# A change to a kernel

A Trainium2 kernel in raw Bass. Each change is traced through the code before it is run; then its result is given, and at the end why.

## The inputs

From the reference program:

~~~python
D_MODEL = 1024
BATCH = 1
SEQ = 256
DEPTH = 2
POOL_WINDOWS = (2, 4, 8, 16)
POOL_WIDTH = 512
POOL_GROUP = POOL_WIDTH // len(POOL_WINDOWS)
N_HEADS = 8
HEAD_DIM = 64
ATTN_WIDTH = N_HEADS * HEAD_DIM
MOBA_BLOCK = 256
MOBA_TOP_K = 3
Q_CHUNK = 64
ROPE_THETA = 10000.0
N_BRANCH = 2
IN_WIDTH = POOL_WIDTH + 3 * ATTN_WIDTH + N_BRANCH * D_MODEL
D_FF = 2816
EPS = 1e-6
NEG = -1e30
GRID_W = 64
NA_HEADS = 8
NA_HEAD_DIM = 64
NA_WIN_ROWS = 8
NA_WIN_COLS = 16
NA_W = NA_HEADS * NA_HEAD_DIM
RET_HEADS = 4
RET_QK_DIM = 128
RET_V_DIM = 256
RET_CHUNK = 128
RET_QK_W = RET_HEADS * RET_QK_DIM
RET_V_W = RET_HEADS * RET_V_DIM
ROPE_BASE = 10000.0
IN_SIZES = (NA_W, NA_W, NA_W, RET_QK_W, RET_QK_W, RET_V_W, RET_V_W, D_MODEL, D_MODEL)
IN_SPLITS = tuple(int(s) for s in np.cumsum(IN_SIZES)[:-1])
D_IN = int(sum(IN_SIZES))
CONV_W = 3
PLE_DIM = 256
LN_EPS = 1e-5
GN_EPS = 1e-6
DEEPNORM_ALPHA = (2.0 * DEPTH) ** 0.25
DEEPNORM_BETA = (8.0 * DEPTH) ** -0.25
def setup_inputs(seed=0):
    out = dict(first_inputs(seed))
    for name, value in second_inputs(seed + 1).items():
        if name != "x":
            out[name + "_2"] = value
    return out
def setup_inputs(seed=0):
    import zlib
    import numpy as np
    out = dict(_drawn_inputs(seed))
    spreads = {}
    factors = {'q_norm': 4.513,
     'k_norm': 4.336,
     'na_rpb_2': 59.161,
     'ret_decay_f_2': 24.512,
     'ret_decay_b_2': 24.624,
     'w_branch_a_2': 2.713,
     'conv_b_2': 8.0}
    for name, (base, spread) in spreads.items():
        noise = np.random.default_rng([zlib.crc32(name.encode()), seed]).standard_normal(out[name].shape)
        drawn = base * np.exp(spread * noise) if base else spread * noise
        out[name] = __import__('jax').numpy.asarray(drawn.astype(out[name].dtype))
    for name, factor in factors.items():
        out[name] = (out[name] * factor).astype(out[name].dtype)
    return out
~~~

## The kernel

This version passes the check below. Parts that the changes do not touch are left out, as marked.

~~~python
from contextlib import ExitStack
import numpy as np
import concourse.bass as bass
from concourse import mybir
F32 = mybir.dt.float32
F32R = mybir.dt.float32r
ACT = mybir.ActivationFunctionType
ALU = mybir.AluOpType
AX_X = mybir.AxisListType.X
P = 128
T = 256
D = 1024
DT = D // P
TT = T // P
DEPTH = 2
D_FF = 2816
PAIRS = D_FF // T
HEADS, HEAD_DIM = 8, 64
HALVES = HEADS // 2
WINDOWS = (2, 4, 8, 16)
POOL_EDGE = max(WINDOWS)
RET_HEADS, RET_QK, RET_V = 4, 128, 256
GRID_W, NA_ROWS, NA_COLS = 64, 8, 16
# ... lines 24 to 37 left out
MIX2 = 42
# ... lines 39 to 42 left out
C_FFN1, C_MIX, C_FFN2, C_GATE, C_SCALE, C_Q, C_K = 0, 8, 16, 24, 40, 44, 45
COLS1 = 46
FT = 2 * D_FF // P
# ... lines 46 to 58 left out
    def __init__(self, sem, hybrid, second=0, setup=0, between=0):
        self.sem = sem
        self.per = (hybrid, second)
        self.before = (setup, setup + DEPTH * hybrid + between)
# ... lines 63 to 65 left out
    def at(self, signal, n):
        return self.layer * signal.per[self.kind] + (signal.before[self.kind] + n)
# ... lines 68 to 78 left out
def hybrid_and_neighbourhood_kernel(nc, xT, stream, cols1, cols2, pool_w, pT, rpb, consts, out):
    ctx = ExitStack()
    with ctx:
# ... lines 82 to 85 left out
        def signal(name, hybrid, second=0, setup=0, between=0):
            return Signal(sem(name), hybrid, second, setup, between)
# ... lines 88 to 91 left out
        in_hi = sb("in_hi", [P, DT, T], F32R)
        in_lo = sb("in_lo", [P, DT, T], F32R)
        att_hi = sb("att_hi", [P, HALVES, T], F32R)
        att_lo = sb("att_lo", [P, HALVES, T], F32R)
        br_hi = sb("br_hi", [P, DT, T], F32R)
        br_lo = sb("br_lo", [P, DT, T], F32R)
# ... lines 98 to 104 left out
        cur = sb("cur", [P, COLS2])
# ... lines 106 to 117 left out
        group = sb("group", [P, 2, TT, 12])
        soft = sb("soft", [P, 2, TT, T])
# ... lines 120 to 123 left out
        area2 = sb("area2", [P, DT, T])
        area3 = sb("area3", [P, DT, T])
        area4 = sb("area4", [P, HEADS * ROW_STEPS * GRID_W])
        area5 = sb("area5", [P, DT, T])
        work = area0
# ... lines 129 to 137 stand in the diff
        u = area4[:, 0:4 * T].rearrange("p (g t) -> p g t", g=4)
        sums = [area4[:, (1 + b) * 4 * T:(2 + b) * 4 * T].rearrange("p (g t) -> p g t", g=4) for b in (0, 1)]
        pool_both = area5[:, 0:4, :].rearrange("p a t -> p (a t)")
        pool_cur = area5[:, 4:6, :].rearrange("p a t -> p (a t)")
        qk_sq = area3[:, 0:4, :].rearrange("p (b a) t -> p b (a t)", b=2)
        silu_g = area4[:, 0:DT * T].rearrange("p (f t) -> p f t", f=DT)
        ret_qk = area2
        ret_v = area3[:, :, :].rearrange("p f t -> p (f t)").rearrange("p (a n) -> p a n", a=TT)
        ret_turn = ret_v[:, :, 3 * T:4 * T]
# ... lines 147 to 152 stand in the diff
        def flat(ap):
            return ap.rearrange("p a t -> p (a t)")
        ident = konst[:, K_IDENT:K_IDENT + P]
        mean_of = konst[:, K_MEAN:K_MEAN + P]
# ... lines 157 to 174 left out
        out_done = sem("out_done")
# ... lines 176 to 180 left out
        xg_ready = signal("xg_ready", 3 * DT, setup=DT)
# ... lines 182 to 194 left out
        gate_taps = signal("gate_taps", 0, PAIRS)
# ... lines 196 to 198 left out
        up_taps = signal("up_taps", 0, PAIRS)
# ... lines 200 to 203 left out
        mix_evac = signal("mix_evac", 16, 32)
        branch_evac = signal("branch_evac", 2, 6)
# ... lines 206 to 219 left out
        pool_in = sem("pool_in")
# ... lines 221 to 227 stand in the diff
        merged_hi = signal("merged_hi", 4, 4)
# ... lines 229 to 240 left out
        xs_hi = signal("xs_hi", 0, 2 * DT, between=DT)
        xs_ready = signal("xs_ready", 0, 2 * DT, between=DT)
# ... lines 243 to 253 left out
        ret_var = signal("ret_var", 0, RET_HEADS)
        ret_rstd = signal("ret_rstd", 0, RET_HEADS)
        ret_o = signal("ret_o", 0, RET_HEADS)
        ret_turned = signal("ret_turned", 0, RET_HEADS)
        ret_y = signal("ret_y", 0, RET_HEADS)
        ret_hi = signal("ret_hi", 0, RET_HEADS)
        ret_ready = signal("ret_ready", 0, RET_HEADS)
        ple_split_hi = signal("ple_split_hi", 0, 1)
        ple_split = signal("ple_split", 0, 1)
# ... lines 263 to 268 stand in the diff
        var_ready = signal("var_ready", 0, 2)
# ... lines 270 to 273 left out
        x_new = signal("x_new", 0, 2 * DT)
        block = ctx.enter_context(nc.Block())
        @block.sync
        def _(sp):
            sp.dma_start(col1[:, :, :].rearrange("p l c -> p (l c)"), cols1).then_inc(col1_in, 16)
            for j in range(HALVES):
                sp.dma_start(flat(x[:, 2 * j:2 * j + 2, :]), xT[:, j * 2 * T:(j + 1) * 2 * T]).then_inc(x_in[j], 16)
            for s in range(SLOTS):
                sp.dma_start(raw[:, s, :], stream[s]).then_inc(raw_full[s], 16)
                if s == 0:
                    sp.dma_start(konst[:, 0:K_COS1], consts[:, 0:K_COS1]).then_inc(matrices_in, 16)
            sp.dma_start(konst[:, K_COS1:CONSTS], consts[:, K_COS1:CONSTS]).then_inc(konst_in, 16)
            sp.dma_start(col2[:, :, :].rearrange("p l c -> p (l c)"), cols2).then_inc(col2_in, 16)
            with sp.Fori(1, STREAM // SLOTS) as n:
                for s in range(SLOTS):
# ... lines 289 to 297 stand in the diff
            pool.memset(eps5, LN_EPS).then_inc(small_set, 1)
# ... lines 299 to 305 left out
            def power(out, base):
                return pool.tensor_tensor(out, base, minus_half.unsqueeze(1).broadcast_to([P, *base.shape[1:]])
                                          if len(base.shape) > 2 else minus_half.broadcast_to([P, TT]), ALU.pow)
            def rest(out, whole, upper):
                return pool.tensor_tensor(out, whole, upper.bitcast(F32), ALU.subtract)
            def norm(here, n):
                pool.wait_ge(ms_ready.sem, here.at(ms_ready, n + 1))
                power(rs[:, :], ms[:, :]).then_inc(rs_ready.sem, 1)
                for k in range(DT):
                    pool.wait_ge(xn_hi.sem, here.at(xn_hi, DT * n + k + 1))
                    rest(in_lo[:, k, :], work_of[n][:, k, :], in_hi[:, k, :]).then_inc(xn_ready.sem, 1)
            def merged_lower(here, merged, upper, lower):
                for j in range(HALVES):
                    pool.wait_ge(merged_hi.sem, here.at(merged_hi, j + 1))
# ... lines 320 to 325 stand in the diff
                    pool.wait_ge(xs_hi.sem, here.at(xs_hi, DT * n + k + 1))
                    rest(br_lo[:, k, :], x[:, k, :], br_hi[:, k, :]).then_inc(xs_ready.sem, 1)
            def sum_squares(here, n):
                first = work_of[n][:, 0:2, :]
                for j in range(1, HALVES):
# ... lines 331 to 333 left out
                    pool.tensor_tensor(first, first, work_of[n][:, 2 * j:2 * j + 2, :], ALU.add).then_inc(sq_sum.sem, 1)
# ... lines 335 to 378 left out
            pool.wait_ge(pool_y.sem, DEPTH)
            load_tables(0, 1)
            with pool.Fori(0, DEPTH) as layer:
                here = Place(1, layer)
                pool.wait_ge(xs_ready.sem, here.at(xs_ready, 0))
                pool.wait_ge(cur_ready.sem, here.at(cur_ready, 1))
                for h in range(RET_HEADS):
                    pool.tensor_tensor(decays[:, h, :], later, cur[:, C_LF + h:C_LF + h + 1].broadcast_to([P, TT * T]),
                                       ALU.mult).then_inc(dist_step.sem, 1)
                    pool.tensor_tensor(backward[:, h, :], earlier, cur[:, C_LB + h:C_LB + h + 1].broadcast_to([P, TT * T]),
                                       ALU.mult).then_inc(dist_step.sem, 1)
                pool.wait_ge(dist_step.sem, here.at(dist_step, 2 * RET_HEADS))
# ... lines 391 to 403 stand in the diff
                    load_tables(nc.s_assert_within(layer + 1, 1, DEPTH - 1, skip_runtime_bounds_check_because="the If bounds it"),
# ... lines 405 to 407 left out
        def _(act):
            def split_hi(s, uses):
                act.wait_ge(raw_full[s], (uses + 1) * 16)
                act.activation(w_hi[:, s, :], raw[:, s, :], ACT.Copy).then_inc(hi_ready[s], 1)
            def chunk_done(here, c, turn=0):
                act.wait_ge(w_used[c % SLOTS], here.uses(c, turn) + 1)
            def split_after(here, c, turn=0):
                split_hi(c % SLOTS, here.uses(c, turn) + 1)
# ... lines 416 to 436 left out
            def ffn(here, c0, f):
                final = c0 + FFN_CHUNKS - 1
                def step(kind, i, c, turn):
                    if c != final:
                        chunk_done(here, c, turn)
                    if c == c0:
                        norm_mean(here, 2 * f)
                        act.activation(glu_a, banks[4][:, :, :], ACT.Copy).then_inc(gate_out.sem, 1)
                        split_after(here, c, turn)
                        act.wait_ge(gate_scaled.sem, here.at(gate_scaled, 2 * f + 1))
                        act.activation(glu_a, glu_a, ACT.Silu).then_inc(gate_act.sem, 1)
                        norm_upper(here, 2 * f)
                        return
                    if kind == "A":
                        act.activation(glu_a, banks[4][:, :, :], ACT.Silu).then_inc(gate_act.sem, 1)
                    if c == c0 + 1:
                        hidden_upper(here, f * PAIRS)
                    if c == final - 2:
                        hidden_upper(here, f * PAIRS + PAIRS - 1, att_hi)
                    if kind == "D" and c < final - 1:
                        hidden_upper(here, i + (f * PAIRS + 1))
                    if c != final:
                        split_after(here, c, turn)
                ffn_walk(act, c0, step)
            def softmax_exp(here, h, keys, scale):
                act.wait_ge(nmax_ready.sem, here.at(nmax_ready, h + 1))
                b = h % 2
                for a in range(TT):
                    part = soft[:, b, a, 0:keys[a]]
# ... lines 466 to 475 left out
            def attention_out(here, j):
                act.wait_ge(pv_done.sem, here.at(pv_done, 2 * j + 2))
                act.activation(att_hi[:, j, :], banks[7][:, j % 2, :], ACT.Copy).then_inc(att_hi_ready.sem, 1)
# ... lines 479 to 486 left out
            with act.Fori(0, DEPTH) as layer:
                here = Place(0, layer)
                split_hi(2, here.uses(2))
# ... lines 490 to 501 stand in the diff
                    bank = banks[4 + m % 2]
                    if m == 0:
                        norm_mean(here, 1)
                    if m < 4:
                        col = C_Q if m < 2 else C_K
                        act.activation(qk[:, 2 * m:2 * m + 2, :], bank[:, :, :], ACT.Copy, scale=cur[:, col:col + 1]
                                       ).then_inc(mix_evac.sem, 1)
                        if m >= 2:
                            act.wait_ge(qk_ms.sem, here.at(qk_ms, m - 1))
                        act.activation(qk_sq[:, m % 2, :], flat(bank[:, :, :]), ACT.Square).then_inc(qk_sq_ready.sem, 1)
                    elif m < 6:
                        act.activation(v_tok[:, :, (m - 4) * T:(m - 3) * T], bank[:, :, :], ACT.Copy
# ... lines 514 to 521 stand in the diff
                    if 1 <= m < 5:
                        p = m - 1
                        act.wait_ge(qk_ms.sem, here.at(qk_ms, m))
                        for a in range(TT):
                            at = a * 2 * HEADS + 4 * p
                            e = act.activation(qk_var[:, a, 4 * p:4 * p + 4], banks[0][:, 0, at:at + 4], ACT.Identity,
                                               bias=floor[:, a:a + 1] if p < 2 else eps6, scale=float(HEAD_DIM) if p < 2 else 1.0)
                        e.then_inc(qk_var_ready.sem, 1)
                    if m == 10:
                        act.wait_ge(pool_y.sem, here.at(pool_y, 1))
                        for g in range(4):
                            act.activation(br_hi[:, g, :], banks[g // 2][:, g % 2, :], ACT.Copy,
                                           scale=cur[:, C_SCALE + g:C_SCALE + g + 1]).then_inc(pool_hi.sem, 1)
                    if 0 <= m - 8 < HEADS:
                        weights_out(here, m - 8, CAUSAL_KEYS)
                    if m >= 10 and m % 2 == 0 and (m - 10) // 2 < HALVES:
# ... lines 538 to 547 stand in the diff
                    if m >= 20:
# ... lines 549 to 557 stand in the diff
                        if m == 4:
                            act.wait_ge(k_spread.sem, here.at(k_spread, 1))
                        act.activation(k_cols[:, :, :].rearrange("p a (h d) -> p a h d", d=HEAD_DIM),
                                       qk_rs[:, :, 4 * p:4 * p + 4].unsqueeze(3).broadcast_to([P, TT, 4, HEAD_DIM]), ACT.Copy
# ... lines 562 to 573 left out
            with act.Fori(0, DEPTH) as layer:
# ... lines 575 to 577 left out
                def layer_norm(n, col_b, spare=lambda: None):
# ... lines 579 to 581 left out
                    for k in range(DT):
# ... lines 583 to 585 left out
                        act.activation(br_hi[:, k, :], work[:, k, :], ACT.Identity,
                                       bias=cur[:, col_b + k:col_b + k + 1]).then_inc(xs_hi.sem, 1)
# ... lines 588 to 591 left out
                for m in range(MIX2):
                    chunk_done(here, m)
                    bank = banks[4 + m % 2]
# ... lines 595 to 618 left out
                    elif m >= 38:
# ... lines 620 to 622 left out
                        act.activation(ple_gate[:, j % 2, :], flat(bank[:, :, :]), ACT.Sigmoid).then_inc(mix_evac.sem, 1)
# ... lines 624 to 630 left out
                        attention_out(here, (m - 8) // 2)
                    if 0 <= m - 5 < HEADS:
# ... lines 633 to 640 stand in the diff
                    if 28 <= m < 31:
                        split_after(here, m)
                        merged_upper(here, merged2, br_hi, m - 28)
                    elif m == 31:
                        merged_upper(here, merged2, br_hi, m - 28)
# ... lines 646 to 649 left out
                    elif m == 36:
                        def ple_first():
                            for a in range(2):
                                e = act.activation(ple_out[:, 2 * a:2 * a + 2, :], banks[4 + a][:, :, :], ACT.Copy)
                            e.then_inc(mix_evac.sem, 1)
                            split_after(here, m)
                        layer_norm(0, C_B1, ple_first)
                    elif m == 37:
                        for a in range(2):
# ... lines 659 to 665 stand in the diff
                    if c < CHUNKS[1] - 2:
                        chunk_done(here, c, turn)
                    if kind == "A":
                        for a in range(2):
                            mid = cur[:, bass.ds(i * 2 + (C_TAP + FT + a), 1)]
                            add = cur[:, bass.ds(i * 2 + (C_CONVB + a), 1)]
                            e = act.activation(glu_a[:, a, :], banks[4][:, a, :], ACT.Identity, bias=add, scale=mid)
                        e.then_inc(gate_act.sem, 1)
                    if kind == "B":
                        for a in range(2):
                            mid = cur[:, bass.ds(i * 2 + (C_TAP + FT + FT // 2 + a), 1)]
                            add = cur[:, bass.ds(i * 2 + (C_CONVB + FT // 2 + a), 1)]
# ... lines 678 to 698 left out
        def _(dve):
# ... lines 700 to 705 left out
            def split_after(here, c, turn=0):
                split_lo(c % SLOTS, here.uses(c, turn) + 1)
            def rest(out, whole, upper):
                return dve.tensor_tensor(out, whole, upper.bitcast(F32), ALU.subtract)
# ... lines 710 to 724 left out
            def ffn(here, c0, f, gains, n_next, next_gains):
                final = c0 + FFN_CHUNKS - 1
                def step(kind, i, c, turn):
                    if c != final:
                        chunk_done(here, c, turn)
                    if c == c0:
                        factor = rstd_norm.unsqueeze(1).broadcast_to([P, 2, T])
                        norm_factor(here, 2 * f)
                        dve.wait_ge(gate_out.sem, here.at(gate_out, f + 1))
                        dve.tensor_tensor(glu_a, glu_a, factor, ALU.mult).then_inc(gate_scaled.sem, 1)
                        norm(here, 2 * f, gains)
                        dve.wait_ge(gate_act.sem, here.at(gate_act, f * PAIRS + 1))
                        dve.tensor_tensor(glu_a, glu_a, factor, ALU.mult).then_inc(gate_scaled.sem, 1)
                        split_after(here, c, turn)
                        return
                    if kind == "B":
                        if c == c0 + 1:
                            dve.wait_ge(gate_scaled.sem, here.at(gate_scaled, 2 * f + 2))
                        else:
                            dve.wait_ge(gate_act.sem, here.at(gate_act, i + (f * PAIRS + 1)))
                            dve.wait_ge(hid_ready.sem, here.at(hid_ready, i + f * PAIRS))
                        dve.tensor_tensor(hidden, glu_a, banks[5][:, :, :], ALU.mult).then_inc(prod_ready.sem, 1)
                    if c == c0 + 1:
                        hidden_lower(here, f * PAIRS)
                    if c == final - 2:
                        hidden_lower(here, f * PAIRS + PAIRS - 1, att_hi, att_lo)
                    if kind == "D" and c < final - 1:
                        hidden_lower(here, i + (f * PAIRS + 1))
                    if c < final - 1:
                        split_after(here, c, turn)
                    elif c == final:
                        for j in range(HALVES):
                            if j < HALVES - 1:
                                dve.wait_ge(acc_done.sem, here.at(acc_done, f * (HALVES - 1) + j + 1))
                            else:
                                chunk_done(here, c)
                            two = x[:, 2 * j:2 * j + 2, :]
                            dve.scalar_tensor_tensor(out=two, in0=banks[j][:, :, :], scalar=0.5, in1=two, op0=ALU.mult,
                                                     op1=ALU.add).then_inc(x_ready.sem, 1)
                            if j >= 1:
                                xg_lower(here, n_next, next_gains, [j - 1])
                        xg_lower(here, n_next, next_gains, [HALVES - 1])
                        split_after(here, c - 1)
                ffn_walk(dve, c0, step)
# ... lines 769 to 795 left out
            def attention_lower(here, j):
                dve.wait_ge(att_hi_ready.sem, here.at(att_hi_ready, j + 1))
                rest(att_lo[:, j, :], banks[7][:, j % 2, :], att_hi[:, j, :]).then_inc(att_ready.sem, 1)
            def turn_pairs(here, n, two, turned, cos, sin, bank):
                dve.wait_ge(qk_rot.sem, here.at(qk_rot, n + 1))
                dve.tensor_tensor(turned[:, :, :], bank[:, :, :], table(sin), ALU.mult).then_inc(qk_sin.sem, 1)
                dve.tensor_tensor(two, two, table(cos), ALU.mult).then_inc(qk_cos.sem, 1)
# ... lines 803 to 808 stand in the diff
            dve.wait_ge(col1_in, 16)
            next_gains(0)
            dve.wait_ge(gain_ready.sem, 1)
            for j in range(HALVES):
                dve.wait_ge(x_in[j], 16)
                dve.sem_inc(x_ready.sem, 1)
# ... lines 815 to 817 left out
            with dve.Fori(0, DEPTH) as layer:
# ... lines 819 to 827 left out
                for m in range(MIX1):
# ... lines 829 to 842 left out
                    if m in (4, 5):
# ... lines 844 to 846 left out
                        dve.tensor_tensor(two, two, banks[p][:, :, :], ALU.mult).then_inc(k_normed.sem, 1)
                    if m == 10:
                        dve.wait_ge(pool_hi.sem, here.at(pool_hi, 4))
                        for g in range(4):
                            e = dve.scalar_tensor_tensor(out=br_lo[:, g, :], in0=banks[g // 2][:, g % 2, :],
# ... lines 852 to 871 stand in the diff
                            if j == 2:
# ... lines 873 to 880 stand in the diff
                                              ).then_inc(merged_ready.sem, 1)
                    if m >= 20:
                        j = m - 20
                        two = x[:, 2 * j:2 * j + 2, :]
                        dve.tensor_tensor(two, two, banks[j][:, :, :], ALU.add).then_inc(x_ready.sem, 1)
                        if j >= 1:
                            xg_lower(here, 2, cur[:, C_FFN2:C_FFN2 + DT], [j - 1])
                    if 0 < m < MIX1 - 2:
                        split_after(here, c)
                xg_lower(here, 2, cur[:, C_FFN2:C_FFN2 + DT], [HALVES - 1])
# ... lines 891 to 899 stand in the diff
            dve.tensor_scalar(steps[3], last, 0.0, None, ALU.min).then_inc(decay_step, 1)
            dve.wait_ge(decay_step, 1)
            dve.tensor_tensor(last[:, :, 0:RET_HEADS], steps[3][:, :, 0:RET_HEADS], steps[2][:, :, 0:RET_HEADS],
# ... lines 903 to 906 left out
            with dve.Fori(0, DEPTH) as layer:
                here = Place(1, layer)
                dve.wait_ge(xs_hi.sem, here.at(xs_hi, 0))
# ... lines 910 to 922 left out
                for m in range(MIX2):
# ... lines 924 to 936 left out
                    if 0 <= m - 15 < RET_HEADS:
# ... lines 938 to 942 left out
                        dve.scalar_tensor_tensor(out=flat(softT[:, h % 2, :, :]), in0=flat(banks[2 + h % 2][:, :, :]),
                                                 scalar=RET_QK ** -0.5, in1=decays[:, h, :], op0=ALU.mult, op1=ALU.mult
                                                 ).then_inc(ret_p.sem, 1)
# ... lines 946 to 956 stand in the diff
                        dve.wait_ge(ret_pv.sem, here.at(ret_pv, h + 1))
                        for a in range(TT):
                            e = dve.bn_stats(group[:, b, a, 0:6], banks[b][:, a, :])
# ... lines 960 to 982 left out
                    if 28 <= m < 32:
                        j = m - 28
                        f = 2 * j
                        part = gates2[:, f:f + 2, :]
# ... lines 987 to 1069 left out
        def _(pe):
# ... lines 1071 to 1112 left out
            def spread(out, cols):
                for a in range(TT):
                    e = pe.matmul(out[:, a * P:(a + 1) * P], cols(a), ident, start=True, stop=True, skip_group_check=True)
# ... lines 1116 to 1122 stand in the diff
                        at = k * D + t * P
                        e = product(acc[t], w_hi[:, s, at:at + P], w_lo[:, s, at:at + P], att_hi[:, k, :],
# ... lines 1125 to 1141 stand in the diff
                        if kind == "A":
                            pe.wait_ge(read_gate.sem, here.at(read_gate, i + f * PAIRS))
                        elif c != c0 + 1:
                            pe.wait_ge(read_up.sem, here.at(read_up, i + f * PAIRS))
                        features(c, two(banks[4 if kind == "A" else 5]), hi, lo, DT)
                ffn_walk(pe, c0, step)
# ... lines 1148 to 1182 left out
            with pe.Fori(0, DEPTH) as layer:
# ... lines 1184 to 1213 left out
                for m in range(MIX1):
# ... lines 1215 to 1240 stand in the diff
                    elif m == 20:
                        features(c, two(banks[m - 20]), in_hi, in_lo, DT, k_first=lambda k: pe.wait_ge(
# ... lines 1243 to 1286 left out
                        weigh_values(here, m - 9, CAUSAL_KEYS)
# ... lines 1288 to 1299 stand in the diff
                        for a in range(TT):
                            e = pe.matmul(banks[7][:, 0, a:a + 1], work[:, f, a * P:(a + 1) * P], mean_of[:, 0:1],
                                          start=f == 0 and a == 0, stop=f == DT - 1, skip_group_check=True)
                    e.then_inc(var_ready.sem, 1)
                def ln_factor(n):
                    pe.wait_ge(ln_rs.sem, here.at(ln_rs, n + 1))
# ... lines 1306 to 1311 stand in the diff
                    bank = banks[4 + m % 2]
                    take(here, m)
                    if 2 <= m < 22:
                        pe.wait_ge(mix_evac.sem, here.at(mix_evac, m - 1))
                    elif m == 22:
                        pe.wait_ge(ret_ready.sem, here.at(ret_ready, RET_HEADS))
                    elif m in (24, 25):
                        pe.wait_ge(mix_evac.sem, here.at(mix_evac, m - 3))
                    elif m == 28:
                        pe.wait_ge(branch_evac.sem, here.at(branch_evac, 1))
# ... lines 1322 to 1341 left out
                    elif 28 <= m < 32:
                        features(m, two(banks[m % 2]), in_hi, in_lo, DT)
# ... lines 1344 to 1353 stand in the diff
                        if m == 36:
# ... lines 1355 to 1395 left out
                    if 0 <= m - 18 < RET_HEADS:
                        h = m - 18
                        pe.wait_ge(ret_o.sem, here.at(ret_o, h + 1))
                        if h >= 1:
                            pe.wait_ge(ret_y.sem, here.at(ret_y, h))
                        for f in range(2):
                            for a in range(TT):
                                e = pe.transpose(banks[6][:, f, a * P:(a + 1) * P], soft[:, h % 2, a, f * P:(f + 1) * P], ident)
                        e.then_inc(ret_turned.sem, 1)
                def up_start(c):
                    if c == MIX2:
# ... lines 1407 to 1413 stand in the diff
def _constants():
# ... lines 1415 to 1438 left out
    col = p % GRID_W
# ... lines 1440 to 1446 left out
def _tile(w, rows, cols):
    part = w[rows, cols]
# ... lines 1449 to 1454 left out
        at = i * T + (D_FF if kind == "B" else 0)
# ... lines 1456 to 1460 left out
def _columns(w, n, first=0):
    return [_tile(w, slice(None), slice(first + i * T, first + (i + 1) * T)) for i in range(n)]
def _stream(a):
    chunks = []
# ... lines 1465 to 1473 stand in the diff
    for l in range(DEPTH):
        w = a["w_in_2"][l]
        chunks += _columns(w, 22)
        chunks += [_tile(a["w_branch_a_2"][l], slice(None), slice(i * wide, (i + 1) * wide)) for i in range(2)]
# ... lines 1478 to 1527 left out
~~~

## The check

Each version is built for the chip and then run in the instruction-level simulator with its race detector on. The run must end, and the outputs must be finite and agree with the reference within bounds. A version can fail by a data race, a semaphore race, a deadlock, NaN or inf, wrong values, a read of memory that it has not written, or a refusal by the build. The simulator fills memory that was never written with NaN and refuses most reads of bytes that still belong to an earlier tile.

## Change 1, to the kernel above

~~~diff
--- before.py
+++ after.py
@@ -129,9 +129,9 @@
         work_of = (area0, area2, area0, area0)
         qk = area0
         v_tok = area1
-        gates1 = area2
+        gates1 = (area2, area3)
         gates2 = area0
-        merged1, merged2 = area3, area2
+        merged1, merged2 = area2, area2
         glu_a = area2[:, 0:2, :]
         glu_b = area2[:, 2:4, :]
         hidden = area2[:, 4:6, :]
@@ -147,6 +147,7 @@
         ple_out = area3
         ple_gate = area1
         backward = area3[:, :, :].rearrange("p (h m) t -> p h (m t)", h=RET_HEADS)
+        z_pairs = area5[:, 0:2, :]
         decays = area5[:, :, :].rearrange("p (h m) t -> p h (m t)", h=RET_HEADS)
         banks = [ctx.enter_context(nc.psum_tensor(f"bank{b}", [P, 2, T], F32)) for b in range(8)]
         rstd_norm, rstd_ln = banks[6][:, 1, :], banks[7][:, 1, :]
@@ -221,7 +222,7 @@
         pool_y = signal("pool_y", 1)
         pool_hi = signal("pool_hi", 4)
         pool_ready = signal("pool_ready", 1)
-        sig_ready = signal("sig_ready", 1)
+        sig_ready = signal("sig_ready", 2)
         attn_pair = signal("attn_pair", 1)
         part_ready = signal("part_ready", 4, 8)
         merged_ready = signal("merged_ready", 4, 4)
@@ -263,6 +264,7 @@
         ple_mul = signal("ple_mul", 0, 4)
         base_ready = signal("base_ready", 0, 4)
         z_ready = signal("z_ready", 0, 2 * HALVES)
+        z_sum = signal("z_sum", 0, 4)
         mu_ready = signal("mu_ready", 0, 2)
         c_ready = signal("c_ready", 0, 2 * DT)
         c_sq = signal("c_sq", 0, 2 * DT)
@@ -289,9 +291,10 @@
                     sp.wait_ge(lo_ready[s], n)
                     sp.dma_start(raw[:, s, :], stream[bass.ds(n * SLOTS + s, 1)].rearrange("a p n -> (a p) n")
                                  ).then_inc(raw_full[s], 16)
-            sp.wait_ge(x_new.sem, DEPTH * 2 * DT)
-            sp.dma_start(out, flat(x[:, :, :])).then_inc(out_done, 16)
-            sp.wait_ge(out_done, 16)
+            for j in range(HALVES):
+                sp.wait_ge(x_new.sem, (2 * DEPTH - 1) * DT + 2 * j + 2)
+                sp.dma_start(out[:, j * 2 * T:(j + 1) * 2 * T], flat(x[:, 2 * j:2 * j + 2, :])).then_inc(out_done, 16)
+            sp.wait_ge(out_done, HALVES * 16)
         @block.gpsimd
         def _(pool):
             pool.memset(eps6, EPS).then_inc(small_set, 1)
@@ -320,6 +323,12 @@
                     rest(lower[:, 2 * j:2 * j + 2, :], merged[:, 2 * j:2 * j + 2, :], upper[:, 2 * j:2 * j + 2, :]
                          ).then_inc(merged_lo.sem, 1)
             def layer_norm(here, n):
+                for j in (1, 2):
+                    pool.wait_ge(z_ready.sem, here.at(z_ready, HALVES * n + j + 1))
+                    if j == 2:
+                        pool.wait_ge(z_sum.sem, here.at(z_sum, 2 * n + 1))
+                    pool.tensor_tensor(z_pairs, x[:, 0:2, :] if j == 1 else z_pairs, x[:, 2 * j:2 * j + 2, :], ALU.add
+                                       ).then_inc(z_sum.sem, 1)
                 pool.wait_ge(ln_var.sem, here.at(ln_var, n + 1))
                 power(rs[:, :], ms[:, :]).then_inc(ln_rs.sem, 1)
                 for k in range(DT):
@@ -391,13 +400,20 @@
                 for h in range(RET_HEADS):
                     pool.tensor_tensor(decays[:, h, :], decays[:, h, :], backward[:, h, :], ALU.add
                                        ).then_inc(dist_ready.sem, 1)
-                for h in range(RET_HEADS):
-                    pool.wait_ge(ret_var.sem, here.at(ret_var, h + 1))
-                    power(group[:, h % 2, :, 11:12], group[:, h % 2, :, 10:11]).then_inc(ret_rstd.sem, 1)
+                for n in range(RET_HEADS + 2):
+                    if n < RET_HEADS:
+                        h = n
+                        pool.wait_ge(ret_var.sem, here.at(ret_var, h + 1))
+                        power(group[:, h % 2, :, 11:12], group[:, h % 2, :, 10:11]).then_inc(ret_rstd.sem, 1)
+                    if n >= 2:
+                        h = n - 2
+                        pool.wait_ge(ret_hi.sem, here.at(ret_hi, h + 1))
+                        rest(in_lo[:, 2 * h:2 * h + 2, :], silu_g[:, 2 * h:2 * h + 2, :], in_hi[:, 2 * h:2 * h + 2, :]
+                             ).then_inc(ret_ready.sem, 1)
                 pool.wait_ge(ple_split_hi.sem, here.at(ple_split_hi, 1))
                 rest(ple_lo[:, :, :], ple_in[:, :, :], ple_hi[:, :, :]).then_inc(ple_split.sem, 1)
                 merged_lower(here, merged2, br_hi, br_lo)
-                pool.wait_ge(ret_y.sem, here.at(ret_y, RET_HEADS))
+                pool.wait_ge(ret_ready.sem, here.at(ret_ready, RET_HEADS))
                 pool.wait_ge(ple_split.sem, here.at(ple_split, 1))
                 layer_norm(here, 0)
                 with pool.If(layer < DEPTH - 1):
@@ -490,12 +506,6 @@
                 ffn(here, 0, 0)
                 norm_input(here, 1, cur[:, C_MIX:C_MIX + DT], range(HALVES))
                 split_hi(2, here.uses(FFN_CHUNKS + 2))
-                def gate_leaves(j, branch, bank, func):
-                    for a in range(2):
-                        f = 2 * j + a
-                        col = C_GATE + DT * branch + f
-                        e = act.activation(gates1[:, f, :], bank[:, a, :], func, bias=cur[:, col:col + 1])
-                    e.then_inc(mix_evac.sem, 1)
                 for m in range(MIX1):
                     c = FFN_CHUNKS + m
                     chunk_done(here, c)
@@ -514,8 +524,13 @@
                                        ).then_inc(mix_evac.sem, 1)
                     elif m < 8:
                         act.activation(u[:, 2 * (m - 6):2 * (m - 5), :], bank[:, :, :], ACT.Copy).then_inc(mix_evac.sem, 1)
-                    elif m < 12:
-                        gate_leaves(m - 8, 0, bank, ACT.Identity)
+                    elif m < 16:
+                        branch, j = (m - 8) // HALVES, (m - 8) % HALVES
+                        for a in range(2):
+                            f = 2 * j + a
+                            col = C_GATE + DT * branch + f
+                            e = act.activation(gates1[branch][:, f, :], bank[:, a, :], ACT.Identity, bias=cur[:, col:col + 1])
+                        e.then_inc(mix_evac.sem, 1)
                     if m == 0:
                         split_after(here, c)
                         norm_upper(here, 1)
@@ -538,10 +553,6 @@
                         attention_out(here, (m - 10) // 2)
                     if 0 <= m - 7 < HEADS:
                         softmax_exp(here, m - 7, CAUSAL_KEYS, lambda a: qk_rs[:, a, m - 7:m - 6])
-                    if 14 <= m < 18:
-                        if m == 14:
-                            act.wait_ge(branch_evac.sem, here.at(branch_evac, 2))
-                        gate_leaves(m - 14, 1, bank, ACT.Sigmoid)
                     if m == 18:
                         for j in range(HALVES):
                             merged_upper(here, merged1, in_hi, j)
@@ -549,9 +560,10 @@
                         norm_input(here, 2, cur[:, C_FFN2:C_FFN2 + DT], [m - 20])
                     if 0 < m < MIX1 - 1:
                         split_after(here, c)
-                    if m == 11:
-                        act.wait_ge(mix_evac.sem, here.at(mix_evac, 12))
-                        act.activation(gates1[:, :, :], gates1[:, :, :], ACT.Sigmoid).then_inc(sig_ready.sem, 1)
+                    if m in (15, 16):
+                        gates = gates1[m - 15]
+                        act.wait_ge(mix_evac.sem, here.at(mix_evac, 12 + 4 * (m - 15)))
+                        act.activation(gates[:, :, :], gates[:, :, :], ACT.Sigmoid).then_inc(sig_ready.sem, 1)
                     if m in (3, 4):
                         p = m - 1
                         act.wait_ge(qk_rs_ready.sem, here.at(qk_rs_ready, p + 1))
@@ -633,8 +645,9 @@
                         softmax_exp(here, m - 5, ALL_KEYS, lambda a: 1.0)
                     if 0 <= m - 18 < RET_HEADS:
                         h = m - 18
+                        split_after(here, m)
                         act.wait_ge(ret_y.sem, here.at(ret_y, h + 1))
-                        act.activation(in_hi[:, 2 * h:2 * h + 2, :], soft[:, h % 2, :, :], ACT.Copy).then_inc(ret_hi.sem, 1)
+                        act.activation(in_hi[:, 2 * h:2 * h + 2, :], silu_g[:, 2 * h:2 * h + 2, :], ACT.Copy).then_inc(ret_hi.sem, 1)
                     if m == 24:
                         act.wait_ge(ple_in_sem, (layer + 1) * 16)
                         act.activation(ple_hi[:, :, :], ple_in[:, :, :], ACT.Copy).then_inc(ple_split_hi.sem, 1)
@@ -659,7 +672,7 @@
                             e = act.activation(ple_out[:, 4 + 2 * a:6 + 2 * a, :], banks[2 + a][:, :, :], ACT.Copy)
                         e.then_inc(mix_evac.sem, 1)
                         split_after(here, m)
-                    else:
+                    elif not 0 <= m - 18 < RET_HEADS:
                         split_after(here, m)
                 def step(kind, i, c, turn):
                     final = c == CHUNKS[1] - 1
@@ -803,6 +816,8 @@
                 dve.wait_ge(qk_sin.sem, here.at(qk_sin, n + 1))
                 dve.wait_ge(qk_cos.sem, here.at(qk_cos, n + 1))
                 dve.tensor_tensor(two, two, turned[:, :, :], ALU.add).then_inc(qk_ready.sem, 1)
+            dve.sem_inc(xs_hi.sem, DT)
+            dve.sem_inc(xs_ready.sem, DT)
             def next_gains(l):
                 dve.tensor_copy(gain1[:, :], col1[:, bass.ds(l, 1), C_FFN1:C_FFN1 + DT].rearrange("p a c -> p (a c)")
                                 ).then_inc(gain_ready.sem, 1)
@@ -852,20 +867,20 @@
                                                          scalar=cur[:, C_SCALE + g:C_SCALE + g + 1],
                                                          in1=br_hi[:, g, :].bitcast(F32), op0=ALU.mult, op1=ALU.subtract)
                         e.then_inc(pool_ready.sem, 1)
-                    if m in (12, 13):
-                        if m == 12:
+                    if m in (16, 17):
+                        if m == 16:
                             dve.wait_ge(sig_ready.sem, here.at(sig_ready, 1))
                         for a in range(2):
-                            f = 4 * (m - 12) + 2 * a
-                            e = dve.tensor_tensor(merged1[:, f:f + 2, :], gates1[:, f:f + 2, :],
-                                                  banks[4 * (m - 12) + a][:, :, :], ALU.mult)
+                            f = 4 * (m - 16) + 2 * a
+                            part = merged1[:, f:f + 2, :]
+                            e = dve.tensor_tensor(part, part, banks[f // 2][:, :, :], ALU.mult)
                         e.then_inc(branch_evac.sem, 1)
                     if m >= 10 and m % 2 == 0 and (m - 10) // 2 < HALVES:
                         attention_lower(here, (m - 10) // 2)
                     if 0 <= m - 7 < HEADS:
                         softmax_weights(here, m - 7)
                     if m == 18:
-                        dve.wait_ge(mix_evac.sem, here.at(mix_evac, 16))
+                        dve.wait_ge(sig_ready.sem, here.at(sig_ready, 2))
                         dve.wait_ge(branch_evac.sem, here.at(branch_evac, 2))
                         for j in range(HALVES):
                             f = 2 * j
@@ -873,8 +888,8 @@
                                 dve.wait_ge(attn_pair.sem, here.at(attn_pair, 1))
                             elif j == 3:
                                 chunk_done(here, c + 1)
-                            part = gates1[:, f:f + 2, :]
-                            dve.tensor_tensor(part, part, banks[(0, 1, 4, 5)[j]][:, :, :], ALU.mult
+                            part = gates1[1][:, f:f + 2, :]
+                            dve.tensor_tensor(part, part, banks[(4, 5, 2, 3)[j]][:, :, :], ALU.mult
                                               ).then_inc(part_ready.sem, 1)
                             dve.wait_ge(part_ready.sem, here.at(part_ready, j + 1))
                             dve.tensor_tensor(merged1[:, f:f + 2, :], merged1[:, f:f + 2, :], part, ALU.add
@@ -891,9 +906,6 @@
                 split_after(here, FFN_CHUNKS + MIX1 - 2)
                 split_lo(2, here.uses(FFN_CHUNKS + MIX1 + 2))
                 ffn(here, FFN_CHUNKS + MIX1, 1, cur[:, C_FFN2:C_FFN2 + DT], 3, gain1)
-            dve.wait_ge(xg_ready.sem, xg_ready.before[1])
-            dve.sem_inc(xs_hi.sem, DT)
-            dve.sem_inc(xs_ready.sem, DT)
             steps = [decay[:, n, :].rearrange("p (l c) -> p l c", l=DEPTH) for n in range(4)]
             last = col2[:, :, C_LF:COLS2]
             dve.wait_ge(decay_scal, 3)
@@ -946,11 +958,8 @@
                     if 0 <= m - 18 < RET_HEADS:
                         h = m - 18
                         dve.wait_ge(ret_turned.sem, here.at(ret_turned, h + 1))
-                        dve.tensor_tensor(soft[:, h % 2, :, :], banks[6][:, :, :], silu_g[:, 2 * h:2 * h + 2, :], ALU.mult
-                                          ).then_inc(ret_y.sem, 1)
-                        dve.wait_ge(ret_hi.sem, here.at(ret_hi, h + 1))
-                        rest(in_lo[:, 2 * h:2 * h + 2, :], soft[:, h % 2, :, :], in_hi[:, 2 * h:2 * h + 2, :]
-                             ).then_inc(ret_ready.sem, 1)
+                        gated = silu_g[:, 2 * h:2 * h + 2, :]
+                        dve.tensor_tensor(gated, gated, banks[6][:, :, :], ALU.mult).then_inc(ret_y.sem, 1)
                     if 0 <= m - 16 < RET_HEADS:
                         h = m - 16
                         b = h % 2
@@ -1116,7 +1125,7 @@
                 return e
             def spread_factor(out):
                 return spread(out, lambda a: rs[:, a:a + 1].broadcast_to([P, P]))
-            def ffn_final(here, c, f, between):
+            def ffn_final(here, c, f):
                 s = c % SLOTS
                 for t in range(DT):
                     for k in range(2):
@@ -1125,17 +1134,13 @@
                                     att_lo[:, k, :], start=False, stop=k == 1)
                     if t % 2:
                         e.then_inc(acc_done.sem if t < DT - 1 else w_used[s], 1)
-                        if between and t >= 3:
-                            between(t // 2 - 1)
-                if between:
-                    between(HALVES - 1)
-            def ffn(here, c0, f, start, hi, lo, read_gate, read_up, between=None):
+            def ffn(here, c0, f, start, hi, lo, read_gate, read_up):
                 def step(kind, i, c, turn):
                     take(here, c, turn)
                     if kind == "D":
                         pe.wait_ge(hid_ready.sem, here.at(hid_ready, i + (f * PAIRS + 1)))
                         if c == c0 + FFN_CHUNKS - 1:
-                            ffn_final(here, c, f, between)
+                            ffn_final(here, c, f)
                         else:
                             features(c, acc, hid_hi, hid_lo, 2, fresh=c == c0 + 4, stop=False)
                     elif not (c0 <= c < c0 + 3 and start(c)):
@@ -1215,26 +1220,21 @@
                     c = FFN_CHUNKS + m
                     bank = banks[4 + m % 2]
                     take(here, c)
-                    if 2 <= m < 12:
+                    if 2 <= m < 16:
                         pe.wait_ge(mix_evac.sem, here.at(mix_evac, m - 1))
-                    elif m == 12:
+                    elif m == 16:
                         pe.wait_ge(pool_ready.sem, here.at(pool_ready, 1))
-                    elif m == 13:
-                        pe.wait_ge(mix_evac.sem, here.at(mix_evac, 12))
-                    elif m in (14, 15):
-                        pe.wait_ge(branch_evac.sem, here.at(branch_evac, 2))
-                    elif m in (16, 17):
-                        pe.wait_ge(mix_evac.sem, here.at(mix_evac, m - 3))
                     elif m == 18:
+                        pe.wait_ge(mix_evac.sem, here.at(mix_evac, 16))
                         pe.wait_ge(att_ready.sem, here.at(att_ready, HALVES))
                     elif m == 19:
-                        pe.wait_ge(mix_evac.sem, here.at(mix_evac, 16))
+                        pe.wait_ge(branch_evac.sem, here.at(branch_evac, 2))
                     if m < 3:
                         norm_start(1, FFN_CHUNKS)(c)
                     elif m in (4, 5):
                         tokens(c, bank, in_hi, in_lo)
-                    elif m in (12, 13, 18, 19):
-                        at = 4 * (m % 6 if m < 18 else m - 18)
+                    elif 16 <= m < 20:
+                        at = (0, 2, 4, 2)[m - 16]
                         outs = two(banks[at]) + two(banks[at + 1])
                         hi, lo = (br_hi, br_lo) if m < 18 else (att_hi, att_lo)
                         features(c, outs, hi, lo, HALVES, tile_done=second_half if m == 19 else None)
@@ -1288,12 +1288,14 @@
                 ffn(here, FFN_CHUNKS + MIX1, 1, norm_start(2, FFN_CHUNKS + MIX1), in_hi, in_lo, gate_act, prod_ready)
             with pe.Fori(0, DEPTH) as layer:
                 here = Place(1, layer)
-                def mean(n, j):
-                    pe.wait_ge(z_ready.sem, here.at(z_ready, HALVES * n + j + 1))
-                    for f in (2 * j, 2 * j + 1):
-                        e = pe.matmul(banks[6][:, 0, :], mean_of, x[:, f, :], start=f == 0, stop=f == DT - 1)
-                    if j == HALVES - 1:
-                        e.then_inc(mu_ready.sem, 1)
+                def mean(n):
+                    pe.wait_ge(z_sum.sem, here.at(z_sum, 2 * n + 2))
+                    for f in range(2):
+                        pe.matmul(banks[6][:, 0, :], mean_of, z_pairs[:, f, :], start=f == 0, stop=False)
+                    pe.wait_ge(z_ready.sem, here.at(z_ready, HALVES * (n + 1)))
+                    for f in (DT - 2, DT - 1):
+                        e = pe.matmul(banks[6][:, 0, :], mean_of, x[:, f, :], start=False, stop=f == DT - 1)
+                    e.then_inc(mu_ready.sem, 1)
                 def variance(n):
                     for f in range(DT):
                         pe.wait_ge(c_sq.sem, here.at(c_sq, DT * n + f + 1))
@@ -1306,6 +1308,8 @@
                     spread_factor(rstd_ln).then_inc(ln_rstd.sem, 1)
                 def settled(n):
                     def wait(k):
+                        if n < 0:
+                            pe.wait_ge(xg_ready.sem, xg_ready.before[1] - DT + k + 1)
                         pe.wait_ge(xs_ready.sem, here.at(xs_ready, DT * n + k + 1))
                     return wait
                 for m in range(MIX2):
@@ -1344,10 +1348,8 @@
                     elif 32 <= m < 36:
                         features(m, two(banks[m - 32]), br_hi, br_lo, DT, k_first=None if m > 32 else lambda k: pe.wait_ge(
                             merged_lo.sem, here.at(merged_lo, k // 2 + 1)))
-                        if m > 32:
-                            mean(0, m - 33)
                         if m == 35:
-                            mean(0, HALVES - 1)
+                            mean(0)
                     elif m in (36, 37):
                         at = 4 if m == 36 else 2
                         outs = two(banks[at]) + two(banks[at + 1])
@@ -1407,7 +1409,8 @@
                         pe.wait_ge(mix_evac.sem, here.at(mix_evac, 32))
                         features(c, two(banks[4]), br_hi, br_lo, DT)
                     return c == MIX2
-                ffn(here, MIX2, 0, up_start, br_hi, br_lo, gate_taps, up_taps, lambda j: mean(1, j))
+                ffn(here, MIX2, 0, up_start, br_hi, br_lo, gate_taps, up_taps)
+                mean(1)
                 variance(1)
                 ln_factor(1)
     return nc
@@ -1465,9 +1468,8 @@
     for l in range(DEPTH):
         w, wide = a["w_in"][l], 4 * P
         chunks += _ffn_chunks(a["ffn1_w_gate_up"][l], a["ffn1_w_down"][l])
-        chunks += _columns(w, 6, 512) + _columns(w, 2) + _columns(w, 4, 2048)
+        chunks += _columns(w, 6, 512) + _columns(w, 2) + _columns(w, 8, 2048)
         chunks += [_tile(a["w_branch_pool"][l], slice(None), slice(i * wide, (i + 1) * wide)) for i in range(2)]
-        chunks += _columns(w, 4, 3072)
         chunks += [_tile(a["w_branch_attn"][l], slice(None), slice(i * wide, (i + 1) * wide)) for i in range(2)]
         chunks += _columns(a["w_out"][l], 4)
         chunks += _ffn_chunks(a["ffn2_w_gate_up"][l], a["ffn2_w_down"][l])
~~~

### Trace

1. Hunks in order.
 - Views: `gates1` becomes (area2, area3), `merged1` becomes area2, and `z_pairs` is area5[0:2].
 - Signals: `sig_ready` counts 2 a layer; `z_sum` is new, 4 a layer.
 - sync: the output leaves in four DMAs on `x_new` counts.
 - gpsimd: `layer_norm` adds pairs of x into `z_pairs`. The retention loop gains the `in_lo` subtraction, and its later wait moves from `ret_y` to `ret_ready`.
 - ACT, hybrid: gate chunks are m 8..15, with sigmoids at m 15 and 16.
 - ACT, second: `split_after` comes before the `ret_y` wait, and `in_hi` is copied from `silu_g`.
 - DVE: `xs_hi`/`xs_ready` increments move to the top. Branch evacuation moves to m 16, 17, and parts use banks 4,5,2,3. The retention product goes in place in `silu_g`, and the `ret_hi` wait goes.
 - PE: `between` goes, mixer waits and banks change, `mean(n)` is whole, and `settled` waits on `xg_ready`.
 - Stream: eight gate tiles precede the pool branch.

2. Stream against loop. `_columns(w, 6, 512)` is m 0..5, two columns are m 6,7, `_columns(w, 8, 2048)` is m 8..15 and ends at 4096, pool branch is 16,17, attention branch 18,19, output 20..23. The old pieces 2048 and 3072 are contiguous. ACT's `(m - 8) // HALVES` gives branch 0 for 8..11 and 1 for 12..15. Data and code agree.

3. `mix_evac` is 16 per hybrid layer: one each for m 0..15. At m=2 PE waits for 1, at m=9 for 8, at m=15 for 14; that is the evacuation of m-2, the last user of the same bank. At m=18 (banks 4,5) it waits for 16, covering m=14 and 15.

4. Do branch banks collide? `(0, 2, 4, 2)[m - 16]` gives 0/1, 2/3, 4/5, 2/3. m=16 waits `pool_ready`, after the ACT and DVE reads of banks 0,1. m=17 has no wait of its own on banks 2,3, and the score code that may use them is left out. However, `weigh_values(here, m - 9, ...)` for head 7 runs at m=16, ahead on PE. Its operands exist only after softmax of head 7 (ACT and DVE at m=14, `weights_out` at 15), so score reads lie behind it. m=19 waits `branch_evac` 2, when DVE has read 0..3 (`banks[f // 2]`, f = 0,2,4,6). Parts read (4,5,2,3): j=0,1 are m=18, j=2 follows `attn_pair`, j=3 follows `chunk_done(here, c + 1)`. m=20 then writes bank 0, already drained; m=22 and 23 write banks 2,3 after m=20's merged waits.

5. `sig_ready`. ACT at m=15 waits `mix_evac` 12, its own gates 8..11, then applies Sigmoid to area2 and makes the count 1. At m=16 it waits 16 and does area3, count 2. DVE waits 1 at m=16 and 2 at m=18. Layer 1 adds 2. No wait is circular: ACT at 15 needs nothing DVE does at 16.

6. Memory of the gates. area3 holds `qk_sq` early; ACT's `act.wait_ge(qk_ms.sem, here.at(qk_ms, m))` at m=4 comes after all PE reads of it, so the writes at m=12 are ordered. The removed ACT wait on `branch_evac` protected area2 from the second branch; that branch now has area3. `merged1` in area2 multiplies in place, then adds the part after `part_ready`. It is next overwritten by `glu_a` in the second FFN, behind PE's use of `merged_lo`, hence behind ACT's and gpsimd's reads. In-place multiply and add give the former values.

7. `in_hi` is rewritten at m=18 by ACT after `chunk_done`; PE's gate reads finish at m=15.

8. Early `xs` increments: `before[1]` is 8, so `at(xs_ready, 0)` = 8 is met at once. What lost its order? PE now waits `xg_ready.before[1] - DT + k + 1`: before[1] = 8 + 2*24 = 56, so 49..56, the last eight splits. gpsimd's area3 and area5 decay writes are still behind its own `merged_lower` of layer 1, whose final `merged_hi` follows DVE's last area3 part, and behind `cur_ready`, whose writer is left out. `pool_y` DEPTH covers `pool_both`/`pool_cur`. Later ACT or gpsimd increments lie above 8 and cannot stand in for it.

9. Retention. DVE writes `silu_g` times bank 6, one PSUM input, and signals `ret_y`; ACT copies to `in_hi` and signals `ret_hi`; gpsimd subtracts from SBUF only and signals `ret_ready`. PE's `in_lo` reads are behind its m=22 wait for four. Could gpsimd stall? n=0: var 1; n=1: var 2; n=2: var 3 then hi 1; n=3: var 4 then hi 2; n=4,5: hi 3, 4. DVE at m=18 produces ret_y 1 and var 3 without waiting for `ret_hi`; ACT at m=18 supplies hi 1. rstd 3 precedes the hi 1 wait, and var 4 needs only earlier items. The chain advances.

10. area4 reuse: `load_tables` comes after the `ret_ready` wait for 4, which implies ACT's copies and gpsimd's own subtractions. The old `ret_y` would not cover those. `soft` is now only transposed; DVE's `ret_turned` wait precedes further head work. The PE `ret_y` wait still guards bank 6.

11. ACT `split_after`: m 18..21 call it in the head branch, and `elif not 0 <= m - 18 < RET_HEADS` skips the second call. Each chunk splits once.

12. `z_pairs`. For n=0, j=1 waits z 2, writes x0+x2 and x1+x3, count 1; j=2 waits 1, adds x4 and x5, count 2. For n=1 counts are 3 and 4. PE waits 2n+2, sums both, then x6, x7 after z 4(n+1): all eight tiles once. Does this overwrite decays? gpsimd first waits `ret_ready` 4, after DVE's `ret_p` reads. The next write to `z_pairs` follows `ln_var`, which follows PE's mean. m=37's banks 2,3 remain protected by the z 4 wait in `mean(0)`.

13. `mean(1)` follows the whole final FFN product; of PE's signals DVE's z needs only `acc_done` and the last `w_used`, so PE and gpsimd do not cross-wait. The `ffn_final` call and signature match.

14. Output: (2*2-1)*8+2j+2 is 26, 28, 30, 32, the last norm's pairs. The `x_new` increments are left out; tile order is implied by the loops over k. Waiting for all 64 of `out_done` is a full count, as the Trainium skill's DMA engines page requires.

15. No fault was met. The riskiest access is PE's m=17 write of banks 2,3, closed by head 7's `weigh_values` ahead of it; next is gpsimd's earlier start on area3/area5, closed by its layer 1 `merged_hi` waits and `pool_y`. The left-out softmax and `cur_ready` lines keep some doubt. The forecast is a pass.

Verdict before the run: it passes the check (chance of passing: 78 in 100).

### Result

The version passed the check.

## Why change 1 passed

A near version failed with a data race:

~~~text
RaceCondition: Single-core race (core 0)
WRITE(soft) without proper synchronization with prior op READ(soft) which is Pool instruction #160, but this WRITE is only synchronized with Pool instructions through #159.
Prior Instruction I-430 :  PL TensorTensor wait:S[ret_hi]>=R[Pool_tmp_417] out=[dt.float32r@in_lo_set:[[2048, 128], [1, 512]]] in=[dt.float32@soft_set:[[1024, 128], [1, 512]], dt.float32@in_hi_set:[[2048, 128], [1, 512]]] op=AluOpType.subtract  update:S[ret_ready]++1
[cut]
~~~

From that version to this one:

~~~diff
--- before.py
+++ after.py
@@ -409,10 +409,10 @@
                         h = n - 2
                         pool.wait_ge(ret_hi.sem, here.at(ret_hi, h + 1))
-                        rest(in_lo[:, 2 * h:2 * h + 2, :], soft[:, h % 2, :, :], in_hi[:, 2 * h:2 * h + 2, :]
+                        rest(in_lo[:, 2 * h:2 * h + 2, :], silu_g[:, 2 * h:2 * h + 2, :], in_hi[:, 2 * h:2 * h + 2, :]
                              ).then_inc(ret_ready.sem, 1)
                 pool.wait_ge(ple_split_hi.sem, here.at(ple_split_hi, 1))
                 rest(ple_lo[:, :, :], ple_in[:, :, :], ple_hi[:, :, :]).then_inc(ple_split.sem, 1)
                 merged_lower(here, merged2, br_hi, br_lo)
-                pool.wait_ge(ret_y.sem, here.at(ret_y, RET_HEADS))
+                pool.wait_ge(ret_ready.sem, here.at(ret_ready, RET_HEADS))
                 pool.wait_ge(ple_split.sem, here.at(ple_split, 1))
                 layer_norm(here, 0)
@@ -648,5 +648,5 @@
                         split_after(here, m)
                         act.wait_ge(ret_y.sem, here.at(ret_y, h + 1))
-                        act.activation(in_hi[:, 2 * h:2 * h + 2, :], soft[:, h % 2, :, :], ACT.Copy).then_inc(ret_hi.sem, 1)
+                        act.activation(in_hi[:, 2 * h:2 * h + 2, :], silu_g[:, 2 * h:2 * h + 2, :], ACT.Copy).then_inc(ret_hi.sem, 1)
                     if m == 24:
                         act.wait_ge(ple_in_sem, (layer + 1) * 16)
@@ -959,6 +959,6 @@
                         h = m - 18
                         dve.wait_ge(ret_turned.sem, here.at(ret_turned, h + 1))
-                        dve.tensor_tensor(soft[:, h % 2, :, :], banks[6][:, :, :], silu_g[:, 2 * h:2 * h + 2, :], ALU.mult
-                                          ).then_inc(ret_y.sem, 1)
+                        gated = silu_g[:, 2 * h:2 * h + 2, :]
+                        dve.tensor_tensor(gated, gated, banks[6][:, :, :], ALU.mult).then_inc(ret_y.sem, 1)
                     if 0 <= m - 16 < RET_HEADS:
                         h = m - 16
~~~

The place most likely to break is the subtraction moved to Pool. Its loop issues `power(group[:, h % 2, :, 11:12], ...)`, signalling `ret_rstd`, and only then `rest` for head n - 2. For n = 2 that is the power of head 2, then the subtraction of head 0; both heads share half 0 of `soft`.

The near version subtracted from `soft[:, h % 2, :, :]`. A DVE write to `soft` that had waited only for head n's `ret_rstd` would be ordered after Pool's power, not after the subtraction that follows it. The message fits this: a read by Pool instruction #160, waiting on `ret_hi`, and a write synchronised only through #159. The writer is not named and its lines are left out; it is likely the normalisation signalled by `ret_o`.

`gated = silu_g[:, 2 * h:2 * h + 2, :]` gives each head its own slice, so no later head writes what Pool and ACT read, and `soft` has no such reader left. Before the next `load_tables`, Pool waits for `ret_ready` of all four heads. Before the change DVE subtracted itself, so DVE's own `ret_stats` wait, ahead of its next write of `soft`, covered that read, and DVE's `ret_hi` wait covered ACT's copy.

Deciding rule, from the code and the message: a wait on a compute instruction's signal covers the producer's compute instructions through the signalling one, not the next.

On a chip. No chip run of this version is shown, and a pass in the simulator leaves that open.

The trace in hindsight. Steps 9 and 10 decided it: the copies and the subtraction read `silu_g`, `soft` is only transposed in the retention part, and `ret_ready` guards area4. Step 9 noted that `ret_rstd` comes before the `ret_hi` wait, but used it only to exclude a stall. Step 15 named the write of banks 2,3 at m=17 as riskiest, not this spot. Steps 4, 8 and 14 rested partly on left-out lines (scores, `cur_ready`, `x_new`); the pass settles those doubts for the simulator.

To carry over. When a read of a buffer with two alternating halves moves to another engine, check that the next writer of that half waits, directly or through another engine's signal, for a signal on that read or on a later compute instruction or drain of the reading engine; a signal from the instruction just before it does not cover the read.
